# A change to a kernel

A Trainium2 kernel in raw Bass. Each change is traced through the code before it is run; then its result is given, and at the end why.

## The inputs

From the reference program:

~~~python
D_MODEL = 1024
BATCH = 1
SEQ = 128
DEPTH = 1
DEC_BATCH = 1
DEC_SEQ = 512
PAST_LEN = 128
GRID_W = 64
MLSTM_WIDTH = 1024
MLSTM_HEADS = 4
MLSTM_HEAD_DIM = MLSTM_WIDTH // MLSTM_HEADS
MLSTM_CHUNK = 64
S5_WIDTH = 512
S5_GROUP = 16
S5_GROUPS = S5_WIDTH // S5_GROUP
S5_STATE = 64
N_EXPERTS = 16
EXPERT_FF = 1536
CAPACITY_FACTOR = 2
N_DIRS = 2
N_MOD = 6
EPS = 1e-6
IN_SPLITS = [MLSTM_WIDTH, 2 * MLSTM_WIDTH, 3 * MLSTM_WIDTH, 4 * MLSTM_WIDTH,
             4 * MLSTM_WIDTH + 4 * MLSTM_HEADS,
             4 * MLSTM_WIDTH + 4 * MLSTM_HEADS + S5_WIDTH,
             4 * MLSTM_WIDTH + 4 * MLSTM_HEADS + S5_WIDTH + D_MODEL]
IN_COLS = 4 * MLSTM_WIDTH + 4 * MLSTM_HEADS + S5_WIDTH + 2 * D_MODEL
kernel_name = "hybrid_mlstm_s5_ec_diffusion_step"
~~~

The reference program's inputs, by name, type and shape:

~~~text
x_prompt: float32 [1, 128, 1024]
x_sample: float32 [1, 512, 1024]
state_mlstm_C: float32 [1, 1, 2, 4, 256, 256]
state_mlstm_n: float32 [1, 1, 2, 4, 256]
state_mlstm_m: float32 [1, 1, 2, 4]
state_s5_re: float32 [1, 1, 2, 32, 64]
state_s5_im: float32 [1, 1, 2, 32, 64]
c: float32 [1, 1024]
c_ctx: float32 [1024]
w_ada: float32 [1, 1024, 6144]
b_ada: float32 [1, 6144]
norm_mix: float32 [1, 1024]
norm_ffn: float32 [1, 1024]
w_in: float32 [1, 1024, 6672]
b_gate: float32 [1, 4, 4]
head_norm: float32 [1, 4, 256]
s5_a_re: float32 [1, 2, 32, 64]
s5_a_im: float32 [1, 2, 32, 64]
s5_log_dt: float32 [1, 2, 32]
s5_b_re: float32 [1, 32, 64, 16]
s5_b_im: float32 [1, 32, 64, 16]
s5_c_re: float32 [1, 2, 32, 16, 64]
s5_c_im: float32 [1, 2, 32, 16, 64]
s5_d: float32 [1, 512]
w_glu: float32 [1, 512, 512]
b_glu: float32 [1, 512]
w_pA: float32 [1, 1024, 1024]
w_pB: float32 [1, 512, 1024]
w_out: float32 [1, 1024, 1024]
w_router: float32 [1, 1024, 16]
b_router: float32 [1, 16]
w_e1: float32 [1, 16, 1024, 1536]
w_e3: float32 [1, 16, 1024, 1536]
w_e2: float32 [1, 16, 1536, 1024]
norm_final: float32 [1024]
~~~

## The kernel

This version passes the check below. Parts that the changes do not touch are left out, as marked.

~~~python
from contextlib import ExitStack
import numpy as np
import concourse.bass as bass
from concourse import mybir
F32 = mybir.dt.float32
F32R = mybir.dt.float32r
U32 = mybir.dt.uint32
I32 = mybir.dt.int32
ALU = mybir.AluOpType
ACT = mybir.ActivationFunctionType
AX = mybir.AxisListType
P = 128
D = 1024
KD = D // P
# ... lines 15 to 22 left out
JL, JC = LAT // L, CTX // L
J = JL + JC
NS_ = (JL + 1) + (JC + 1)
QG = 8
NQ = GN // QG
E, FF = 16, 1536
# ... lines 29 to 36 stand in the diff
C_Q, C_K, C_V, C_O, C_G = 0, MW, 2 * MW, 3 * MW, 4 * MW
C_U = C_G + 4 * H
C_GA = C_U + SW
C_GB = C_GA + D
NSLOT = 3
PC_C, PC_BADA, PC_NMIX, PC_NFFN, PC_NFIN, PC_HN, PC_BGLU, PC_BR = 0, 16, 64, 72, 80, 88, 96, 100
PC_N = 116
def bc(ap, shape):
    return ap.to_broadcast(shape)
class Chain:
    def __init__(self, eng, sem):
        self.eng, self.sem, self.n = eng, sem, 0
# ... lines 49 to 52 left out
def program(nc, ar, out):
    with ExitStack() as ctx:
        def sb(name, shape, dt=F32, stack=None):
            return (stack or ctx).enter_context(nc.sbuf_tensor(name, shape, dt))
        sems = {}
        def sem(name):
            if name not in sems:
                sems[name] = ctx.enter_context(nc.semaphore(name))
            return sems[name]
# ... lines 62 to 67 left out
        PS = [ctx.enter_context(nc.psum_tensor(f"bank{i}", [P, 512], F32)) for i in range(8)]
        par = sb("par", [P, PC_N])
        consts = sb("consts", [P, 3, P])
        ident, mask_f, mask_b = consts[:, 0, :], consts[:, 1, :], consts[:, 2, :]
        meanw = sb("meanw", [P, P])
        modT = sb("modT", [P, 48, 2])
        gain = sb("gain", [P, 2, KD, 2])
        xT = sb("xT", [P, KD, TOK])
        rsb = sb("rsb", [P, TOK])
        sq = sb("sq", [P, 2, TOK])
        gpar = sb("gpar", [H, 6])
        wr = sb("wr", [P, KD, E])
        hT = sb("hT", [P, KD, TOK])
# ... lines 81 to 116 left out
        landed, before, per_slot, last_in = [], [], [0] * NSLOT, [None] * NSLOT
        for c, (_, _, _, slot) in enumerate(plan):
# ... lines 119 to 123 left out
        def wslot(c):
            return W[:, plan[c][3], :].rearrange("p (k n) -> p k n", k=KD)
        def wslot_AB(c, kind):
            lo, kt = (0, KD) if kind == "A" else (KD * 256, 4)
# ... lines 128 to 140 left out
        def pe_ada(pe, c, bank):
            have_weights(pe, ada_at(c))
            for k in range(KD):
                g = 32 * (k % 4)
                mm = pe.matmul(PS[bank][g:g + 32, :], cs[:, k, :], wslot(ada_at(c))[:, k, :], start=(k < 4),
# ... lines 146 to 148 left out
            for n in range(4):
                mm = pe.matmul(PS[bank][:, 2 * n:2 * n + 2], adar[:, c % 2, n * P:(n + 1) * P], sel4[:],
                               start=True, stop=True)
            mm.then_inc(sem("ada_turned"), 1)
        def act_ada(act, c, bank):
            act.wait_ge(sem("ada_done"), c + 1)
            act.activation(adar[:, c % 2, :], PS[bank][:, :], ACT.Copy).then_inc(sem("ada_row"), 1)
        def dve_ada(dve, c, bank):
            dve.wait_ge(sem("ada_turned"), c + 1)
            dve.tensor_tensor(modT[:, 4 * c:4 * c + 4, :], PS[bank][:, 0:8].rearrange("p (n s) -> p n s", s=2),
                              bc(par[:, PC_BADA + 4 * c:PC_BADA + 4 * c + 4].unsqueeze(2), [P, 4, 2]),
                              ALU.add).then_inc(sem("mod_in"), 1)
        def dve_gain(dve, n, pc):
            return dve.scalar_tensor_tensor(gain[:, n], modT[:, 24 * n + 8:24 * n + 16, :], 1.0,
                                            bc(par[:, pc:pc + 8].unsqueeze(2), [P, KD, 2]), ALU.add, ALU.mult)
        MS = {0: (6, 7), 1: (0, 1), 2: (6, 7)}
        def pe_mean_square(pe, n):
            for k in range(KD):
                pe.wait_ge(sem("squares"), 8 * n + k + 1)
                pe.matmul(PS[MS[n][0]][:, 0:LAT], meanw[:], sq[:, k % 2, 0:LAT], start=(k == 0), stop=(k == 7))
                pe.matmul(PS[MS[n][1]][:, 0:CTX], meanw[:], sq[:, k % 2, LAT:TOK], start=(k == 0),
                          stop=(k == 7)).then_inc(sem("squares_summed"), 1)
        def act_square(act, n, k):
            if k >= 2:
                act.wait_ge(sem("squares_summed"), 8 * n + k - 1)
            act.activation(sq[:, k % 2, :], xT[:, k, :], ACT.Square).then_inc(sem("squares"), 1)
# ... lines 175 to 182 left out
        def dve_normalise(dve, n):
            dve.wait_ge(sem("rms"), n + 1)
            for k in range(KD):
                if k >= 2:
                    dve.wait_ge(sem("modulated"), 8 * n + k - 1)
                dve.tensor_tensor(sq[:, k % 2, :], xT[:, k, :], rsb[:], ALU.mult).then_inc(sem("normalised"), 1)
        def act_modulate(act, n, dst):
            for k in range(KD):
# ... lines 191 to 193 left out
                act.activation(dst[:, k, 0:LAT], sq[:, k % 2, 0:LAT], ACT.Identity,
                               scale=gain[:, n, k, 0:1], bias=modT[:, 24 * n + k, 0:1])
                act.activation(dst[:, k, LAT:TOK], sq[:, k % 2, LAT:TOK], ACT.Identity,
# ... lines 197 to 209 left out
        wg = sb("wg", [P, KD, 16], F32, s5)
        gbias = sb("gbias", [16, 1], F32, s5)
        cs = sb("cs", [P, KD, 32], F32, s5)
# ... lines 213 to 216 left out
        with ExitStack() as st:
            pw = sb("pw", [P, 2, L + 1, GN], F32, st)
            posT = spare[:, 0:KD * LAT].rearrange("p (k t) -> p k t", k=KD)
# ... lines 220 to 226 left out
            def _(sp):
                sp.dma_start(par[:], ar["par"]).then_inc(sem("par_in"), 16)
                sp.dma_start(s5p[:], ar["s5p"]).then_inc(sem("s5p_in"), 16)
                load_weights(sp, 1)
                sp.dma_start(consts[:], ar["consts"]).then_inc(sem("consts_in"), 16)
                load_weights(sp, 2)
                sp.dma_start(xT[:], ar["xT"]).then_inc(sem("x_in"), 16)
                sp.dma_start(posT[:], ar["posT"]).then_inc(sem("x_in"), 16)
                load_weights(sp, 3)
                sp.dma_start(s5bc[:], ar["s5bc"]).then_inc(sem("s5bc_in"), 16)
                load_weights(sp, 4)
                sp.dma_start(s5d[:], ar["s5d"]).then_inc(sem("small_in"), 16)
                sp.dma_start(gpar[:], ar["gpar"]).then_inc(sem("small_in"), 16)
                sp.dma_start(gbias[:], ar["gbias"]).then_inc(sem("small_in"), 16)
                sp.dma_start(wg[:].rearrange("p k n -> p (k n)"), ar["w_g"]).then_inc(sem("small_in"), 16)
                load_weights(sp, CH_U + 1)
                sp.wait_ge(sem("small_in"), 64)
            @block.gpsimd
            def _(pool):
# ... lines 246 to 251 left out
                wr = bc(t5[:, 7, :].unsqueeze(2), [P, GN, GC])
                wi = bc(t5[:, 8, :].unsqueeze(2), [P, GN, GC])
# ... lines 254 to 260 left out
                for t in range(NT):
                    pool.dma_start(ar["moe"][t * P:(t + 1) * P, :], zero[:]).then_inc(sem("moe_zero"), 16)
                pool.wait_ge(sem("moe_zero"), 16 * NT)
            @block.scalar
            def _(act):
# ... lines 266 to 268 left out
                act.activation(cs[:, :, 0:2], par[:, PC_C:PC_C + 16].rearrange("p (k s) -> p k s", s=2),
                               ACT.Silu).then_inc(sem("c_silu"), 1)
# ... lines 271 to 280 left out
                for k in range(KD):
# ... lines 282 to 288 left out
            def _(pe):
                pe.wait_ge(sem("c_silu"), 1)
                pe.wait_ge(sem("sel4_set"), 1)
                pe_ada(pe, 0, 0)
                pe_ada(pe, 1, 1)
                pe.wait_ge(sem("meanw_set"), 1)
                pe_mean_square(pe, 0)
                for c in (2, 3):
                    pe.wait_ge(sem("mod_in"), c - 1)
                    pe_ada(pe, c, c % 2)
            @block.vector
            def _(dve):
                v = chain(dve, "dve")
                dve.wait_ge(sem("consts_in"), 16)
                dve.tensor_reduce(sel4[:], ident.rearrange("p (g x) -> p x g", g=4)[:, 0:2, :], AX.X,
# ... lines 304 to 340 left out
                for m in (1, 2, 4):
                    cmul(pw[:, 0, m + 1:2 * m + 1, :], pw[:, 1, m + 1:2 * m + 1, :],
                         pw[:, 0, 1:m + 1, :], pw[:, 1, 1:m + 1, :],
                         bc(pw[:, 0, m:m + 1, :], [P, m, GN]), bc(pw[:, 1, m:m + 1, :], [P, m, GN]), t4(m))
# ... lines 345 to 364 left out
                for k in range(KD):
# ... lines 366 to 376 left out
        def turn_u(sp, m):
            sp.wait_ge(sem("u_copied"), m + 1)
            sp.dma_start(ar["u"][m * P:(m + 1) * P, :], sq[:, m % 2, :]).then_inc(sem(f"u_out{m % 2}"), 16)
# ... lines 380 to 382 left out
        def coefficients_in(eng, p, q):
# ... lines 384 to 387 left out
            pr, pi = (bc(pwd[:, r, :, g].rearrange("p i g -> p g i").unsqueeze(3), s) for r in range(2))
            br, bi = (bc(bb[:, r, g, :].unsqueeze(2), s) for r in range(2))
# ... lines 390 to 398 left out
        def coefficients_out(eng, p, q):
            g = slice(QG * q, QG * q + QG)
            s = [P, QG, L + 1, GC]
            pr, pi = (bc(pwc[:, r, :, g].rearrange("p i g -> p g i").unsqueeze(3), s) for r in range(2))
            br, bi = (bc(s5bc[:, 2 + r, g, :].unsqueeze(2), s) for r in range(2))
# ... lines 404 to 415 left out
        with ExitStack() as st:
# ... lines 417 to 422 left out
            uF = sq
# ... lines 424 to 427 left out
            def _(sp):
                sp.wait_ge(sem("gates_copied"), 2)
                for g in range(4):
                    sp.dma_start(G[:, g, :], g16[H * g:H * g + H, :]).then_inc(sem("gates_turned"), 16)
                for m in range(3):
                    turn_u(sp, m)
                load_weights(sp, CH_A + 1)
            @block.gpsimd
            def _(pool):
                p = chain(pool, "pool")
                coefficients_in(pool, p, 0)
                coefficients_out(pool, p, 0)
            @block.tensor
            def _(pe):
                for k in range(KD):
# ... lines 443 to 446 left out
                for m in range(4):
                    if m >= 2:
                        pe.wait_ge(sem("u_copied"), m - 1)
                    for k in range(KD):
# ... lines 451 to 462 left out
            def _(act):
# ... lines 464 to 467 left out
                def out_u(m):
# ... lines 469 to 473 left out
                    act.activation(dst[:, JL:J, :], PS[4 + m % 2][:, 0:CTX].rearrange("p (j i) -> p j i", i=L),
                                   ACT.Copy).then_inc(sem("u_copied"), 1)
# ... lines 476 to 519 left out
        with ExitStack() as st:
# ... lines 521 to 534 left out
            def _(sp):
                turn_u(sp, 3)
                sp.wait_ge(sem("m_ready"), 1)
                with nc.allow_non_contiguous_dma(reason="eight values"):
                    sp.dma_start(out["m"].rearrange("d h -> h d"), mrow[:]).then_inc(sem("m_out"), 16)
                sp.wait_ge(sem("m_out"), 16)
                for q in range(NQ):
                    sp.wait_ge(sem("lags_ready"), q + 1)
                    if q:
                        sp.wait_ge(sem("s5_y_done"), 2 * q)
                    for i in range(L):
                        sp.dma_start(T[GC * i:GC * i + GC, :, :],
                                     Kt[:, :, (L - 1 - i) * GC:(2 * L - 1 - i) * GC]).then_inc(sem("toeplitz_in"), 16)
                    load_weights(sp, CH_A + 2 * q + 3)
                sp.wait_ge(sem("xfin_ready"), NQ)
                for r in range(2):
                    sp.dma_start(out["s5"][r], xfin[:, r, :]).then_inc(sem("s5_out"), 16)
                sp.wait_ge(sem("s5_out"), 32)
            @block.tensor
            def _(pe):
# ... lines 555 to 573 left out
                def lags(q):
# ... lines 575 to 579 left out
                    for g in range(QG):
                        n = 4 * q + g // 2
                        bank = 6 + n % 2
# ... lines 583 to 586 left out
                        for d, (at, m0) in enumerate(((FW, 0), (BW, 1))):
                            for r in range(2):
                                mm = pe.matmul(PS[bank][0:GC, o + at:o + at + P], bbz[:, d, r, g, :],
                                               CA[:, r, g, m0:m0 + L, :], start=(k == 0 and g % 2 == 0), stop=(k == 3),
                                               skip_group_check=True)
# ... lines 592 to 618 left out
            def _(act):
                def turned_coefficients(q):
                    for b in range(4):
                        act.wait_ge(sem("cb_turned"), 4 * q + b + 1)
                        act.activation(CT[:, b // 2, 4 * (b % 2):4 * (b % 2) + 4, :].rearrange("p g j -> p (g j)"),
                                       PS[2 + b][:], ACT.Copy).then_inc(sem("ct_copied"), 1)
                def additions(q):
                    if q:
                        act.wait_ge(sem("xp_copied"), q)
                    for r in range(2):
                        for b in range(2):
# ... lines 630 to 635 left out
                            act.activation(V[B, r, gg, JL + 2:NS_], src[B, :, JL:J][:, :, ::-1],
                                           ACT.Copy).then_inc(sem("v_copied"), 1)
                turned_coefficients(0)
                additions(0)
                for q in range(NQ):
                    for b in range(4):
# ... lines 642 to 644 left out
                        act.activation(Kt[:, 2 * b:2 * b + 2, :].rearrange("p g x -> p (g x)"),
                                       PS[6 + b % 2][0:GC, 0:2 * (2 * L - 1) * GC],
                                       ACT.Copy).then_inc(sem("lags_copied"), 1)
# ... lines 648 to 660 left out
                    for b in range(2):
                        act.wait_ge(sem("s5_y_done"), 2 * q + b + 1)
                        c0 = (QG * q + 4 * b) * GC
                        act.activation(zC[:, :, c0:c0 + 4 * GC].rearrange("p i (g c) -> p g i c", c=GC),
                                       PS[b][0:J, :].rearrange("p (g i c) -> p g i c", g=4, i=L),
                                       ACT.Copy).then_inc(sem("z_copied"), 1)
# ... lines 667 to 750 left out
            def _(sp):
                sp.dma_start(wgl[:].rearrange("p k n -> p (k n)"), ar["w_glu"]).then_inc(sem("wglu_in"), 16)
                load_weights(sp, CH_H + NSLOT)
            @block.tensor
            def _(pe):
                for b in range(8):
                    if b >= 4:
                        pe.wait_ge(sem("z_in"), b - 3)
                    for i in range(4):
                        mm = pe.transpose(PS[b % 4][:, i * J:(i + 1) * J],
                                          zC[:, 4 * (b % 2) + i, (b // 2) * P:(b // 2 + 1) * P], ident[0:J, 0:J])
                    mm.then_inc(sem("z_turned"), 1)
                pe.wait_ge(sem("wglu_in"), 16)
                pe.wait_ge(sem("z_in"), 8)
                for m in range(4):
                    if m >= 2:
                        pe.wait_ge(sem("glu_sig"), m - 1)
                    for k in range(4):
                        w = wgl[:, k, m * P:(m + 1) * P]
                        pe.matmul(PS[4 + m % 2][:, :], w, zT[:, k, 0:LAT], start=(k == 0), stop=(k == 3))
                        mm = pe.matmul(PS[6 + m % 2][:, 0:CTX], w, zT[:, k, LAT:TOK], start=(k == 0), stop=(k == 3))
                    mm.then_inc(sem("glu_done"), 1)
            @block.scalar
            def _(act):
                act.wait_ge(sem("z_in"), 8)
                for m in range(4):
                    act.activation(gz[:, m, :], zT[:, m, :], ACT.Gelu_apprx_tanh).then_inc(sem("gelu"), 1)
                for m in range(4):
                    act.wait_ge(sem("glu_done"), m + 1)
                    if m >= 2:
                        act.wait_ge(sem("hb_ready"), m - 1)
                    b = par[:, PC_BGLU + m:PC_BGLU + m + 1]
                    act.activation(sg[:, m % 2, 0:LAT], PS[4 + m % 2][:, :], ACT.Sigmoid, bias=b)
                    act.activation(sg[:, m % 2, LAT:TOK], PS[6 + m % 2][:, 0:CTX], ACT.Sigmoid,
                                   bias=b).then_inc(sem("glu_sig"), 1)
            @block.vector
            def _(dve):
                for b in range(8):
                    dve.wait_ge(sem("z_turned"), b + 1)
                    dst = zT[:, b // 2, :].rearrange("p (j i) -> p i j", i=L)[:, 4 * (b % 2):4 * (b % 2) + 4, :]
                    dve.tensor_copy(dst, PS[b % 4][:, 0:4 * J].rearrange("p (i j) -> p i j", i=4)
                                    ).then_inc(sem("z_in"), 1)
                dve.wait_ge(sem("gelu"), 4)
                for m in range(4):
                    dve.wait_ge(sem("glu_sig"), m + 1)
                    dve.tensor_tensor(hbT[:, m, :], gz[:, m, :], sg[:, m % 2, :], ALU.mult).then_inc(sem("hb_ready"), 1)
        s5.close()
        haT = spare[:, 0:KD * TOK].rearrange("p (k t) -> p k t", k=KD)
        with ExitStack() as st:
# ... lines 800 to 822 left out
            def _(sp):
                for h in range(H):
                    if h:
                        sp.wait_ge(sem("pv_done"), 10 * h)
                    for d in range(2):
                        sp.dma_start(C0[:, 2 * d:2 * d + 2, :], Cn[h, d]).then_inc(sem("c0_in"), 16)
                    load_weights(sp, CH_H + 2 * h + 4)
                load_weights(sp, CH_M + NSLOT)
            @block.gpsimd
            def _(pool):
                for h in range(H):
                    pool.wait_ge(sem("co_ready"), 4 * (h + 1))
                    for d in range(2):
                        pool.dma_start(Cout[h, d], Co[:, 2 * d:2 * d + 2, :]).then_inc(sem("c_out"), 16)
                pool.wait_ge(sem("c_out"), 32 * H)
            @block.tensor
            def _(pe):
# ... lines 840 to 842 left out
                def proj_qk(h):
                    c = CH_H + 2 * h
                    have_weights(pe, c)
                    for m in range(4):
                        u = 9 * h + m
                        proj_wait(u)
                        for k in range(KD):
# ... lines 850 to 852 left out
                    for m in range(4):
                        for k in range(KD):
# ... lines 855 to 857 left out
                def proj_vo(h):
                    c = CH_H + 2 * h + 1
                    have_weights(pe, c)
                    for t in range(NT):
                        u = 9 * h + 4 + t
                        proj_wait(u)
                        for k in range(KD):
# ... lines 865 to 919 left out
                def turn(h):
                    b = h % 2
                    pe.wait_ge(sem("hn_ready"), h + 1)
                    for r, bank in enumerate((5, 3, 4)):
                        n = 2 if r < 2 else 1
                        for f in range(2):
                            for t in range(n):
                                o = (f * n + t) * P
                                mm = pe.transpose(PS[bank][:, o:o + P], hacc[:, 2 * r + t, f * P:(f + 1) * P], ident)
                        if r == 2:
                            for k in range(2):
                                o = (2 + k) * P
                                mm = pe.transpose(PS[bank][:, o:o + P], qk[:, b, 2 + k, LAT:TOK], ident)
# ... lines 933 to 951 left out
            def _(act):
                a = chain(act, "act")
                def out_qk(h):
                    for m in range(4):
                        u = 9 * h + m
                        act.wait_ge(sem("qk_done"), 5 * h + m + 1)
                        act.activation(qk[:, h % 2, m, 0:LAT], PS[u % 2][:, :], ACT.Copy,
                                       scale=DH ** -0.5 if m < 2 else 1.0).then_inc(sem("proj_copied"), 1)
                    act.wait_ge(sem("qk_done"), 5 * h + 5)
                    for x in range(2):
                        ins = act.activation(qk[:, h % 2, 2 * x:2 * x + 2, LAT:TOK],
                                             PS[2][:, 256 * x:256 * x + 256].rearrange("p (m t) -> p m t", m=2),
                                             ACT.Copy, scale=1.0 if x else DH ** -0.5)
                    ins.then_inc(sem("proj_copied"), 1)
                def out_vo(h):
                    for t in range(NT):
                        u = 9 * h + 4 + t
                        act.wait_ge(sem("vo_done"), NT * h + t + 1)
                        act.activation(vt[:, h % 2, t, 0:DH], PS[u % 2][:, 0:DH], ACT.Copy)
# ... lines 971 to 991 left out
                def inter(h):
                    for n in range(8):
# ... lines 994 to 997 left out
                        act.activation(Qs[:, d, :], PS[6 + d][:, 0:DH + 1], ACT.Copy,
                                       scale=colT[:, t, 2 + d, h:h + 1]).then_inc(sem("inter_ready"), 1)
                def finish(h):
                    act.wait_ge(sem("ms_inv"), h + 1)
                    act.activation(rs5[:], ssq[:], ACT.Sqrt).then_inc(sem("rs_ready"), 1)
                    for r, bank in enumerate((5, 3, 4)):
                        act.wait_ge(sem("h_turned"), 3 * h + r + 1)
                        w = 256 if r < 2 else P
                        for f in range(2):
                            ins = act.activation(haT[:, 2 * h + f, r * 256:r * 256 + w], PS[bank][:, f * w:(f + 1) * w],
                                                 ACT.Copy, scale=par[:, PC_HN + 2 * h + f:PC_HN + 2 * h + f + 1])
# ... lines 1009 to 1011 left out
                    for n in range(4):
                        act.wait_ge(sem("c_done"), 4 * h + n + 1)
                        act.activation(Co[:, n, :], PS[6 + n % 2][:, 0:DH + 1], ACT.Copy).then_inc(sem("co_ready"), 1)
# ... lines 1015 to 1025 left out
            def _(dve):
                v = chain(dve, "dve")
                def weigh(h):
                    dve.wait_ge(sem("m_spread"), h + 1)
                    for d, mask in enumerate((mask_f, mask_b)):
                        dve.tensor_tensor(negMd[:, d, 0:LAT].rearrange("p (s t) -> p s t", s=4),
                                          PS[3 + d][:, :].rearrange("p (s t) -> p s t", s=4),
                                          bc(mask.unsqueeze(1), [P, 4, P]), ALU.add)
# ... lines 1034 to 1080 left out
                dve.tensor_copy(selH[:], bc(ident[0:H, 0:H].unsqueeze(2), [H, H, P])).then_inc(sem("sel_ready"), 1)
# ... lines 1082 to 1087 left out
        for e in range(E + 1):
            for name in ("w1", "w3"):
                moe_pieces += [(name, e, c) for c in range(4) if e < E]
            moe_pieces += [("w2", e - 1, c) for c in range(4) if e]
        piece_at = {x: n for n, x in enumerate(moe_pieces)}
# ... lines 1093 to 1095 left out
        def ring(n):
            s = n % NR
# ... lines 1098 to 1100 left out
        def load_piece(sp, n):
            name, e, c = moe_pieces[n]
            sp.dma_start(ring(n), ar["w_e" + name[1]][e, c]).then_inc(sem(f"piece_in{n % NR}"), 16)
        with ExitStack() as st:
            mg = sb("mg", [P, KD, TOK], F32, st)
# ... lines 1106 to 1127 left out
            def _(sp):
                sp.dma_start(wr[:].rearrange("p k e -> p (k e)"), ar["w_router"]).then_inc(sem("wr_in"), 16)
                load_weights(sp, len(plan))
                sp.wait_ge(sem("parts_ready"), ends["B3"])
                for n in range(3):
                    load_piece(sp, n)
                sp.wait_ge(sem("parts_ready"), ends["O0"])
                load_piece(sp, 3)
                sp.wait_ge(sem("parts_ready"), ends["O1"])
                load_piece(sp, 4)
            @block.tensor
            def _(pe):
                for n, (kind, m, k) in enumerate(steps):
                    _, _, _, width, j0 = operands(n)
                    pe.wait_ge(sem("parts_ready"), n + 1)
                    for j in range(width // P):
                        for x in range(2):
                            bank = 2 * (j0 + j) + x
                            if k == 0:
                                if kind in "AB":
                                    pe.wait_ge(sem("gate_sig"), 8 * m + bank + 1)
                                elif kind == "O" and m:
                                    pe.wait_ge(sem("x2_ready"), j + 1)
                                elif m or kind == "O":
                                    pe.wait_ge(sem("branch_used"), 8 * (m - 1 if kind == "G" else 3) + bank + 1)
                            for i, (wp, ap) in enumerate(((w_h, a_h), (w_h, a_l), (w_l, a_h))):
                                mm = pe.matmul(PS[bank][:, 0:TH], wp[:, n % RING, j * P:(j + 1) * P],
# ... lines 1155 to 1160 left out
                for k in range(KD):
# ... lines 1162 to 1166 left out
            def _(act):
# ... lines 1168 to 1174 left out
                for n, (kind, m, k) in enumerate(steps):
# ... lines 1176 to 1181 left out
                    act.activation(a_h[:, n % RING, :], a_raw, ACT.Copy)
                    act.activation(w_h[:, n % RING, 0:width], w_raw, ACT.Copy).then_inc(sem("high_ready"), 1)
                    after_step(n, "G", sigmoids)
                for k in range(KD):
# ... lines 1186 to 1190 left out
            def _(dve):
# ... lines 1192 to 1229 left out
                    dve.tensor_tensor(w_l[:, n % RING, 0:width], w_raw, w_h[:, n % RING, 0:width].bitcast(F32),
                                      ALU.subtract).then_inc(sem("parts_ready"), 1)
                    after_step(n, "ABO", leave)
                leave("O", 1)
                dve_gain(dve, 1, PC_NFFN).then_inc(sem("gain_ready"), 1)
                dve_inverse_mean(dve, v, 1, tmp)
# ... lines 1236 to 1242 stand in the diff
            lgT = rsb[0:E, :]
            lg = sb("lg", [P, NT, E], F32, st)
            mx = sb("mx", [P, NT], F32, st)
            af = sb("af", [E, TOK], F32, st)
# ... lines 1247 to 1253 stand in the diff
            @block.sync
            def _(sp):
                for n in range(5, 8):
                    load_piece(sp, n)
                sp.wait_ge(sem("h2_out"), 16 * NT)
                for n in range(8, AHEAD_MOE):
                    load_piece(sp, n)
            @block.gpsimd
            def _(pool):
                for t in range(NT):
                    pool.wait_ge(sem("htok_ready"), t + 1)
                    pool.dma_start(ar["h2"][t * P:(t + 1) * P, :], token_rows(t)).then_inc(sem("h2_out"), 16)
                pool.wait_ge(sem("h2_out"), 16 * NT)
            @block.tensor
            def _(pe):
                pe.wait_ge(sem("lgT_ready"), 1)
                for t in range(NT):
                    mm = pe.transpose(PS[7][:, E * t:E * t + E], lgT[:, t * P:(t + 1) * P], ident[0:E, 0:E])
                mm.then_inc(sem("logits_turned"), 1)
                for t in range(NT):
                    if t >= 2:
                        pe.wait_ge(sem("htok_ready"), t - 1)
                    for k in range(KD):
                        mm = pe.transpose(PS[1 + 2 * (t % 2) + k // 4][:, (k % 4) * P:(k % 4 + 1) * P],
                                          hT[:, k, t * P:(t + 1) * P], ident)
                    mm.then_inc(sem("h2_turned"), 1)
                pe.wait_ge(sem("aff_ready"), 1)
                for t in range(NT):
# ... lines 1282 to 1290 stand in the diff
                act.activation(lg[:], lg[:], ACT.Exp).then_inc(sem("lg_exp"), 1)
                for t in range(NT):
                    act.wait_ge(sem("h2_turned"), t + 1)
                    for x in range(2):
                        ins = act.activation(token_rows(t)[:, x * 512:(x + 1) * 512], PS[1 + 2 * (t % 2) + x][:, :],
                                             ACT.Copy)
                    ins.then_inc(sem("htok_ready"), 1)
            @block.vector
            def _(dve):
# ... lines 1300 to 1304 left out
                v(dve.tensor_tensor(lg[:], PS[7][:, 0:NT * E].rearrange("p (t e) -> p t e", t=NT),
                                    bc(par[:, PC_BR:PC_BR + E].unsqueeze(1), [P, NT, E]), ALU.add))
                v(dve.tensor_reduce(mx[:], lg[:], AX.X, ALU.max))
                dve.tensor_tensor(lg[:], lg[:], bc(mx[:].unsqueeze(2), [P, NT, E]),
# ... lines 1309 to 1312 left out
                dve.tensor_tensor(lg[:], lg[:], bc(mx[:].unsqueeze(2), [P, NT, E]),
                                  ALU.mult).then_inc(sem("aff_ready"), 1)
                dve.wait_ge(sem("aff_turned"), 1)
                dve.tensor_copy(af[:, 0:LAT], PS[5][0:E, :])
                v(dve.tensor_copy(af[:, LAT:TOK], PS[6][0:E, 0:CTX]))
                for lo, hi, at, cap in ((0, LAT, 0, CAPL), (LAT, TOK, CAPL, CAPC)):
                    for o in range(at, at + cap, 8):
                        v(dve.max(topv[:, o:o + 8], af[:, lo:hi]))
# ... lines 1321 to 1344 stand in the diff
                for n in range(AHEAD_MOE, len(moe_pieces)):
                    sp.wait_ge(sem("piece_used"), n - NR + 1)
                    load_piece(sp, n)
            @block.gpsimd
            def _(pool):
                def gather(e):
                    if e >= 2:
                        pool.wait_ge(sem("x_turned"), e - 1)
                    pool.indirect_dma_start(out=xe[:, e % 2, :], out_offset=None, in_=ar["h2"][:, :],
                                            in_offset=bass.IndirectOffsetOnAxis(ap=gidx[:, e:e + 1], axis=0)
                                            ).then_inc(sem(f"xe_in{e % 2}"), 16)
                def scatter(e):
                    pool.wait_ge(sem("y_ready"), e + 1)
                    if e:
                        pool.wait_ge(sem(f"y_out{(e - 1) % 2}"), 16 * ((e - 1) // 2 + 1))
                    pool.indirect_dma_start(out=ar["moe"][:, :],
# ... lines 1361 to 1367 stand in the diff
                    if e + 3 < E:
                        gather(e + 3)
                    scatter(e)
                pool.wait_ge(sem("y_out0"), 16 * E // 2)
# ... lines 1372 to 1456 stand in the diff
                        take_x(e + 1)
# ... lines 1458 to 1496 stand in the diff
            yT = sb("yT", [P, KD, TOK], F32, st)
            tmp = sb("tmp9", [P, TOK], F32, st)
            block = st.enter_context(nc.Block())
            @block.sync
            def _(sp):
                for t in range(NT):
                    sp.dma_start(mt[:, t, :], ar["moe"][t * P:(t + 1) * P, :]).then_inc(sem("mt_in"), 16)
                for k in range(KD):
                    sp.wait_ge(sem("y_done"), k + 1)
                    sp.dma_start(out["yT"][:, k, :], yT[:, k, :]).then_inc(sem("yT_out"), 16)
                sp.wait_ge(sem("yT_out"), 16 * KD)
            @block.tensor
            def _(pe):
                pe.wait_ge(sem("mt_in"), 16 * NT)
                for k in range(KD):
                    if k >= 3:
                        pe.wait_ge(sem("x3_ready"), k - 2)
                    for t in range(NT):
                        dst = PS[k % 3][:, t * P:(t + 1) * P] if t < 4 else PS[3 + k % 3][:, 0:CTX]
                        mm = pe.transpose(dst, mt[:, t, k * P:(k + 1) * P], ident)
                    mm.then_inc(sem("moe_turned"), 1)
                pe_mean_square(pe, 2)
            @block.scalar
            def _(act):
                for k in range(KD):
                    act.wait_ge(sem("x3_ready"), k + 1)
                    act_square(act, 2, k)
                act_rms(act, 2, tmp)
            @block.vector
            def _(dve):
                v = chain(dve, "dve")
                for k in range(KD):
                    dve.wait_ge(sem("moe_turned"), k + 1)
                    dve.scalar_tensor_tensor(xT[:, k, 0:LAT], PS[k % 3][:, :], modT[:, 40 + k, 0:1], xT[:, k, 0:LAT],
                                             ALU.mult, ALU.add)
                    dve.scalar_tensor_tensor(xT[:, k, LAT:TOK], PS[3 + k % 3][:, 0:CTX], modT[:, 40 + k, 1:2],
                                             xT[:, k, LAT:TOK], ALU.mult, ALU.add).then_inc(sem("x3_ready"), 1)
                dve_inverse_mean(dve, v, 2, tmp)
                dve.wait_ge(sem("rms"), 3)
                for k in range(KD):
                    dve.scalar_tensor_tensor(yT[:, k, :], xT[:, k, :], par[:, PC_NFIN + k:PC_NFIN + k + 1], rsb[:],
                                             ALU.mult, ALU.mult).then_inc(sem("y_done"), 1)
# ... lines 1539 to 1549 left out
def kernel(**inputs):
# ... lines 1551 to 1554 left out
    both = lambda a: np.concatenate([a, a], 0)
# ... lines 1556 to 1590 left out
    for n, k, w in (("w_e1", 2, FF), ("w_e3", 2, FF), ("w_e2", 3, D)):
# ... lines 1592 to 1594 left out
    ar = {k: nc.dram_tensor(k + "_dram", a.shape, mybir.dt.from_np(a.dtype), kind="ExternalInput").ap()
          for k, a in arrays.items()}
    ar["moe"] = nc.dram_tensor("moe_dram", (TOK, D), F32, kind="Internal").ap()
    ar["u"] = nc.dram_tensor("u_dram", (SW, TOK), F32, kind="Internal").ap()
    ar["h2"] = nc.dram_tensor("h2_dram", (TOK, D), F32, kind="Internal").ap()
    shapes = {"yT": (P, KD, TOK), "Cn": (2, H, DH, DH + 1), "m": (2, H), "s5": (2, P, GN)}
# ... lines 1601 to 1609 left out
~~~

## The check

Each version is built for the chip and then run in the instruction-level simulator with its race detector on. The run must end, and the outputs must be finite and agree with the reference within bounds. A version can fail by a data race, a semaphore race, a deadlock, NaN or inf, wrong values, a read of memory that it has not written, or a refusal by the build. The simulator fills memory that was never written with NaN and refuses most reads of bytes that still belong to an earlier tile.

## Change 1, to the kernel above

~~~diff
--- before.py
+++ after.py
@@ -29,8 +29,7 @@
 CAPL, CAPC = 2 * LAT // E, 2 * CTX // E
 CAP = CAPL + CAPC
 NRAW = 3
-NG, TJ, NJ = 4, 32, 3
-FC = FF // NG
+NF = FF // P
 NR, PIECE, AHEAD_MOE = 10, 3072, 10
 EPS = 1e-6
 IN_COLS = 4 * MW + 4 * H + SW + 2 * D
@@ -1236,7 +1235,7 @@
                 dve_normalise(dve, 1)
         acts.close()
         moe = ctx.enter_context(ExitStack())
-        gvr = sb("gvr", [P, NJ, E], F32, moe)
+        gval = sb("gval", [CAP, E], F32, moe)
         gidx = sb("gidx", [CAP, E], I32, moe)
         ring_tail.append(sb("ring_tail", [P, NR - len(SLOTS), PIECE], F32, moe))
         with ExitStack() as st:
@@ -1247,7 +1246,6 @@
             topv = sb("topv", [E, CAP], F32, st)
             topi = sb("topi", [E, CAP], U32, st)
             topf = sb("topf", [E, CAP], F32, st)
-            topr = sb("topr", [E, NJ, NG, TJ], F32, st)
             block = st.enter_context(nc.Block())
             def token_rows(t):
                 return ring_tail[0][:, 3 + t // 3, (t % 3) * D:(t % 3 + 1) * D]
@@ -1282,9 +1280,8 @@
                     mm = pe.transpose(PS[5 + t // 4][0:E, (t % 4) * P:(t % 4 + 1) * P], lg[:, t, :], ident)
                 mm.then_inc(sem("aff_turned"), 1)
                 pe.wait_ge(sem("top_ready"), 1)
-                for j in range(NJ):
-                    pe.transpose(PS[7][:, E * j:E * j + E], topr[:, j].rearrange("e g t -> e (g t)"), ident[0:E, 0:E])
-                pe.transpose(PS[7][0:CAP, NJ * E:NJ * E + E], topf[:], ident[0:E, 0:E]).then_inc(sem("top_turned"), 1)
+                pe.transpose(PS[7][0:CAP, 0:E], topv[:], ident[0:E, 0:E])
+                pe.transpose(PS[7][0:CAP, E:2 * E], topf[:], ident[0:E, 0:E]).then_inc(sem("top_turned"), 1)
             @block.scalar
             def _(act):
                 act.wait_ge(sem("lg_shifted"), 1)
@@ -1321,24 +1318,20 @@
                         v(dve.max_index(topi[:, o:o + 8], topv[:, o:o + 8], af[:, lo:hi]))
                         if o + 8 < at + cap:
                             v(dve.match_replace(af[:, lo:hi], topv[:, o:o + 8], af[:, lo:hi], -1.0))
-                v(dve.memset(topr[:], 0.0))
                 v(dve.tensor_copy(topf[:], topi[:]))
-                for j in range(NJ):
-                    n = min(TJ, CAP - TJ * j)
-                    dve.tensor_copy(topr[:, j, :, 0:n], bc(topv[:, TJ * j:TJ * j + n].unsqueeze(1), [E, NG, n]))
                 dve.tensor_scalar(topf[:, CAPL:CAP], topf[:, CAPL:CAP], float(LAT), None,
                                   ALU.add).then_inc(sem("top_ready"), 1)
                 dve.wait_ge(sem("top_turned"), 1)
-                dve.tensor_copy(gvr[:].rearrange("p j e -> p (j e)"), PS[7][:, 0:NJ * E])
-                dve.tensor_copy(gidx[:], PS[7][0:CAP, NJ * E:NJ * E + E])
+                dve.tensor_copy(gval[:], PS[7][0:CAP, 0:E])
+                dve.tensor_copy(gidx[:], PS[7][0:CAP, E:2 * E])
         with ExitStack() as st:
             rows = hT[:].rearrange("p k t -> p (k t)")
             xe = rows[0:CAP, 0:2 * D].rearrange("p (b d) -> p b d", b=2)
             ys = rows[0:CAP, 2 * D:4 * D].rearrange("p (b d) -> p b d", b=2)
-            x = sb("x", [P, 2, KD, TJ * NG], F32, st)
-            sl = sq[:].rearrange("p a b -> p (a b)")[:, 0:NJ * FC].rearrange("p (j f) -> p j f", j=NJ)
-            hid = sb("hid", [P, NJ, FC], F32, st)
-            hidT = sb("hidT", [P, 2, NJ, FC], F32, st)
+            x = sb("x", [P, 2, KD, CAP], F32, st)
+            sl = sq[:].rearrange("p a b -> p (a b)")[:, 0:NF * CAP].rearrange("p (h n) -> p h n", h=2)
+            hid = sb("hid", [P, 2, NF, CAP], F32, st)
+            yT = sb("yT_e", [P, KD, CAP], F32, st)
             block = st.enter_context(nc.Block())
             @block.sync
             def _(sp):
@@ -1361,7 +1354,6 @@
                                             out_offset=bass.IndirectOffsetOnAxis(ap=gidx[:, e:e + 1], axis=0),
                                             in_=ys[:, e % 2, :], in_offset=None, compute_op=ALU.add
                                             ).then_inc(sem(f"y_out{e % 2}"), 16)
-                pool.memset(x[:, :, :, CAP:TJ * NG], 0.0).then_inc(sem("x_padded"), 1)
                 for e in range(3):
                     gather(e)
                 for e in range(E):
@@ -1372,85 +1364,87 @@
                 pool.wait_ge(sem("y_out1"), 16 * E // 2)
             @block.tensor
             def _(pe):
+                def have_piece(n):
+                    pe.wait_ge(sem(f"piece_in{n % NR}"), 16 * (n // NR + 1))
                 def turn_x(e):
                     pe.wait_ge(sem(f"xe_in{e % 2}"), 16 * (e // 2 + 1))
                     if e >= 3:
                         pe.wait_ge(sem("y_ready"), e - 2)
+                    if e:
+                        pe.wait_ge(sem("x_ready"), e)
                     for k in range(KD):
                         mm = pe.transpose(PS[6 + k // 4][:, (k % 4) * CAP:(k % 4 + 1) * CAP],
                                           xe[:, e % 2, k * P:(k + 1) * P], ident[0:CAP, 0:CAP])
                     mm.then_inc(sem("x_turned"), 1)
-                def have_piece(n):
-                    pe.wait_ge(sem(f"piece_in{n % NR}"), 16 * (n // NR + 1))
+                def turn_y(e):
+                    pe.wait_ge(sem("yT_ready"), e + 1)
+                    for d in range(KD):
+                        mm = pe.transpose(PS[6 + d // 4][0:CAP, (d % 4) * P:(d % 4 + 1) * P], yT[:, d, :], ident)
+                    mm.then_inc(sem("y_turned"), 1)
                 def up(name, e, bank):
                     for c in range(4):
                         n = piece_at[name, e, c]
                         have_piece(n)
                         w = ring(n)[:, 0:2 * FF].rearrange("p (k f) -> p k f", k=2)
                         for k in range(2):
-                            for j in range(NJ):
-                                for g in range(NG):
-                                    mm = pe.matmul(PS[bank + j][TJ * g:TJ * g + TJ, 0:FC],
-                                                   x[:, e % 2, 2 * c + k, TJ * j:TJ * j + TJ],
-                                                   w[:, k, FC * g:FC * g + FC], start=(c == 0 and k == 0),
-                                                   stop=(c == 3 and k == 1))
+                            for f in range(NF):
+                                mm = pe.matmul(PS[bank + f // 6][:, (f % 6) * CAP:(f % 6 + 1) * CAP],
+                                               w[:, k, f * P:(f + 1) * P], x[:, e % 2, 2 * c + k, :],
+                                               start=(c == 0 and k == 0 and f % 6 == 0), stop=(c == 3 and k == 1),
+                                               skip_group_check=True)
                         mm.then_inc(sem("piece_used"), 1)
-                        if name == "w1" and c == 1 and e + 1 < E:
+                        if name == "w1" and c == 0 and e >= 2:
+                            turn_y(e - 2)
+                        if name == "w1" and c == 2 and e + 1 < E:
                             turn_x(e + 1)
-                    return mm
-                def turn_hid(e):
+                def down(e):
                     pe.wait_ge(sem("hid_ready"), e + 1)
-                    for j in range(NJ):
-                        for b in range(3):
-                            mm = pe.transpose(PS[j][:, b * P:b * P + P], hid[:, j, b * P:b * P + P], ident)
-                    mm.then_inc(sem("hid_turned"), 1)
-                def down(e):
-                    pe.wait_ge(sem("hidT_ready"), e + 1)
                     if e:
-                        pe.wait_ge(sem("y_ready"), e)
-                    if e + 2 < E:
-                        pe.wait_ge(sem("x_ready"), e + 3)
+                        pe.wait_ge(sem("yT_ready"), e)
                     for c in range(4):
                         n = piece_at["w2", e, c]
                         have_piece(n)
                         w = ring(n)[:, 0:3 * D].rearrange("p (t d) -> p t d", t=3)
-                        for b in range(3):
-                            for j in range(NJ):
-                                for g in range(NG):
-                                    mm = pe.matmul(PS[6 + j // 2][TJ * g:TJ * g + TJ, 256 * (j % 2):256 * (j % 2) + 256],
-                                                   hidT[:, e % 2, j, b * P + TJ * c:b * P + TJ * c + TJ],
-                                                   w[:, b, 256 * g:256 * g + 256],
-                                                   start=(c == 0 and b == 0 and j != 1), stop=(c == 3 and b == 2),
-                                                   skip_group_check=True)
+                        for t in range(3):
+                            for d in range(KD):
+                                mm = pe.matmul(PS[4 + d // 4][:, (d % 4) * CAP:(d % 4 + 1) * CAP],
+                                               w[:, t, d * P:(d + 1) * P], hid[:, e % 2, 3 * c + t, :],
+                                               start=(c == 0 and t == 0 and d % 4 == 0), stop=(c == 3 and t == 2),
+                                               skip_group_check=True)
                         mm.then_inc(sem("piece_used"), 1)
-                        if c == 1 and e + 1 < E:
-                            turn_hid(e + 1)
+                        if e == E - 1 and c == 0:
+                            turn_y(e - 1)
                 turn_x(0)
                 for e in range(E):
                     pe.wait_ge(sem("x_ready"), e + 1)
                     if e:
-                        pe.wait_ge(sem("hidT_ready"), e)
+                        pe.wait_ge(sem("silu_ready"), e)
                     up("w1", e, 0)
                     if e:
                         pe.wait_ge(sem("hid_ready"), e)
-                    up("w3", e, 3)
+                    up("w3", e, 2)
                     if e:
                         down(e - 1)
-                    else:
-                        turn_hid(0)
                 down(E - 1)
+                turn_y(E - 1)
             @block.scalar
             def _(act):
                 def take_x(e):
                     act.wait_ge(sem("x_turned"), e + 1)
-                    if e == 0:
-                        act.wait_ge(sem("x_padded"), 1)
                     if e >= 2:
                         act.wait_ge(sem("piece_used"), piece_at["w3", e - 2, 3] + 1)
                     for y in range(2):
-                        ins = act.activation(x[:, e % 2, 4 * y:4 * y + 4, 0:CAP],
-                                             PS[6 + y][:, 0:4 * CAP].rearrange("p (k c) -> p k c", k=4), ACT.Copy)
+                        ins = act.activation(x[:, e % 2, 4 * y:4 * y + 4, :].rearrange("p k c -> p (k c)"),
+                                             PS[6 + y][:, 0:4 * CAP], ACT.Copy)
                     ins.then_inc(sem("x_ready"), 1)
+                def take_y(e):
+                    act.wait_ge(sem("piece_used"), piece_at["w2", e, 3] + 1)
+                    if e:
+                        act.wait_ge(sem("y_turned"), e)
+                    for y in range(2):
+                        ins = act.activation(yT[:, 4 * y:4 * y + 4, :].rearrange("p k c -> p (k c)"),
+                                             PS[4 + y][:, 0:4 * CAP], ACT.Copy)
+                    ins.then_inc(sem("yT_ready"), 1)
                 take_x(0)
                 for e in range(E):
                     if e + 1 < E:
@@ -1458,39 +1452,35 @@
                     act.wait_ge(sem("piece_used"), piece_at["w1", e, 3] + 1)
                     if e:
                         act.wait_ge(sem("hid_ready"), e)
-                    for j in range(NJ):
-                        ins = act.activation(sl[:, j, :], PS[j][:, 0:FC], ACT.Silu)
+                    for h in range(2):
+                        ins = act.activation(sl[:, h, :], PS[h][:, 0:6 * CAP], ACT.Silu)
                     ins.then_inc(sem("silu_ready"), 1)
-                    act.wait_ge(sem("hid_turned"), e + 1)
-                    if e >= 2:
-                        act.wait_ge(sem("piece_used"), piece_at["w2", e - 2, 3] + 1)
-                    for j in range(NJ):
-                        ins = act.activation(hidT[:, e % 2, j, :], PS[j][:, 0:FC], ACT.Copy)
-                    ins.then_inc(sem("hidT_ready"), 1)
-            @block.vector
-            def _(dve):
-                def take_y(e):
-                    dve.wait_ge(sem("piece_used"), piece_at["w2", e, 3] + 1)
-                    if e >= 2:
-                        dve.wait_ge(sem(f"y_out{e % 2}"), 16 * (e // 2))
-                    for j in range(NJ):
-                        n = min(TJ, CAP - TJ * j)
-                        for g in range(NG):
-                            ins = dve.tensor_scalar(ys[TJ * j:TJ * j + n, e % 2, 256 * g:256 * g + 256],
-                                                    PS[6 + j // 2][TJ * g:TJ * g + n, 256 * (j % 2):256 * (j % 2) + 256],
-                                                    gvr[TJ * g:TJ * g + n, j, e:e + 1], None, ALU.mult)
-                    ins.then_inc(sem("y_ready"), 1)
-                for e in range(E):
-                    dve.wait_ge(sem("silu_ready"), e + 1)
-                    dve.wait_ge(sem("piece_used"), piece_at["w3", e, 3] + 1)
-                    if e:
-                        dve.wait_ge(sem("hid_turned"), e)
-                    for j in range(NJ):
-                        ins = dve.tensor_tensor(hid[:, j, :], sl[:, j, :], PS[3 + j][:, 0:FC], ALU.mult)
-                    ins.then_inc(sem("hid_ready"), 1)
                     if e:
                         take_y(e - 1)
                 take_y(E - 1)
+            @block.vector
+            def _(dve):
+                def leave_y(e):
+                    dve.wait_ge(sem("y_turned"), e + 1)
+                    if e >= 2:
+                        dve.wait_ge(sem(f"y_out{e % 2}"), 16 * (e // 2))
+                    for h in range(2):
+                        ins = dve.tensor_scalar(ys[:, e % 2, 512 * h:512 * h + 512], PS[6 + h][0:CAP, :],
+                                                gval[:, e:e + 1], None, ALU.mult)
+                    ins.then_inc(sem("y_ready"), 1)
+                for e in range(E):
+                    if e >= 2:
+                        leave_y(e - 2)
+                    dve.wait_ge(sem("silu_ready"), e + 1)
+                    dve.wait_ge(sem("piece_used"), piece_at["w3", e, 3] + 1)
+                    if e >= 2:
+                        dve.wait_ge(sem("piece_used"), piece_at["w2", e - 2, 3] + 1)
+                    for h in range(2):
+                        ins = dve.tensor_tensor(hid[:, e % 2, 6 * h:6 * h + 6, :].rearrange("p f c -> p (f c)"),
+                                                sl[:, h, :], PS[2 + h][:, 0:6 * CAP], ALU.mult)
+                    ins.then_inc(sem("hid_ready"), 1)
+                leave_y(E - 2)
+                leave_y(E - 1)
         moe.close()
         with ExitStack() as st:
             mt = sb("mt", [P, NT, D], F32, st)
~~~

### Trace

**1. The hunks, in order.**
- Constants: `NG, TJ, NJ, FC` go and `NF = FF // P` = 12 comes. LAT is 512 and CTX is 128, so CAPL = 64, CAPC = 16, CAP = 80.
- `gvr` becomes `gval` [80, 16] and `topr` goes. The routing block transposes `topv` and `topf` into PS[7] columns 0:16 and 16:32.
- `x` becomes [P,2,8,80]. `sl` is a 960-float view of `sq` (1280 floats). `hid` is [P,2,12,80]. `hidT` goes and `yT` [P,8,80] comes.
- Pool: the `x_padded` memset goes.
- PE: weights become the stationary operand. w1 uses banks 0 and 1, w3 banks 2 and 3, down banks 4 and 5, and `turn_x` and the new `turn_y` share banks 6 and 7. `turn_hid` goes. New semaphores are `yT_ready` and `y_turned`.
- ACT: `take_y` copies banks 4 and 5 to `yT`.
- DVE: `leave_y` scales banks 6 and 7 into `ys`; `hid` is written double-buffered.

**2. Space and names.** `hid` plus `hidT` were 4608 + 9216 bytes; `hid` plus `yT` are now 7680 + 2560. `x` falls from 8192 to 5120. SBUF shrinks. No printed line still uses the removed constants; the host packing lines are left out. The waits on `x_padded`, `hid_turned` and `hidT_ready` disappear with their increments.

**3. Routing.** `topv` is read by the PE after `top_ready` 1, whose increment sits on the DVE `tensor_scalar` of `topf`, after the chained `max` steps. `topv[:]` is [16, 80] with `ident[0:E, 0:E]`, giving [80, 16], which fits `PS[7][0:CAP, 0:E]`. `gval` and `gidx` are filled after `top_turned` and used in the next block. Legal shapes, and all bytes written.

**4. Does the weight order still match?** Formerly `hidT[..., b*P + TJ*c ...]` carried row 384c + 128b + p against `w[:, b, ...]`. Now `hid[:, e % 2, 3 * c + t, :]` holds row 128(3c + t) + p, the same number. For w1, `2 * c + k` is unchanged. Arithmetic agrees.

**5. Accumulation groups.** In `up`, f = 0..5 fill columns 0:480 of one bank and f = 6..11 the next. Start is set only at c = k = 0, f % 6 = 0. By the Trainium skill's PSUM page that clears the written bits of the whole bank for the written quadrants, here all four. Then f = 1..5 find clear bits and overwrite, and later passes add. `down` does the same with d % 4 = 0 and 320 columns. Sums are right.

**6. Banks 0 to 5 and the buffers.**
- w1 of e waits `silu_ready` e, so ACT has read banks 0 and 1.
- w3 of e waits `hid_ready` e, so DVE has read banks 2 and 3.
- `down(e)` waits `yT_ready` e, so ACT has read banks 4 and 5.
- DVE writes `hid[:, e % 2]` after `piece_used` reaches w2 of e-2.
- ACT rewrites `sl` after `hid_ready` e.
- ACT rewrites `yT` after `y_turned` e, so `turn_y(e-1)` has read it.
- ACT rewrites `x[:, e % 2]` after w3 of e-2.

Each reuse has its wait.

**7. Does anything wait for ever?** PE e = 0: w1, `turn_x(1)`, w3. PE e = 1: w1, `turn_x(2)`, w3, `down(0)`. ACT e = 1: `take_x(2)`, silu(1), `take_y(0)`, which wants w2 of 0 and gets it from `down(0)`. PE e = 2: w1 c = 0, `turn_y(0)` with `yT_ready` 1, then at c = 2 `turn_x(3)`, wanting `y_ready` 1. DVE at e = 2 begins with `leave_y(0)`, which wants only `y_turned` 1. Gather(3) wants `x_turned` 2 and precedes scatter(0). A middle trip e = 8 has the same shape: `turn_y(6)`, `leave_y(6)` giving `y_ready` 7, `turn_x(9)` wanting 7. At the end, `turn_y(14)` wants `yT_ready` 15 from `take_y(14)`, which needs w2 of 14 and `y_turned` 14; `take_y(15)` needs `y_turned` 15. No cycle.

**8. Banks 6 and 7: who may overwrite whom?** Writers are `turn_x` and `turn_y`; readers are ACT `take_x` and DVE `leave_y`. Steady trip e:
- `turn_y(e-2)` follows the wait `x_ready` e+1 at the head of the trip, so `take_x(e)` has read the banks.
- `turn_x(e+1)` waits `y_ready` e-1, so `leave_y(e-2)` has read them.

The alternation holds while `turn_x` keeps coming. It stops after `turn_x(15)` in trip 14, which waited `y_ready` 13.

**9. The tail.** Trip 15: `turn_y(13)` after w1 c = 0, with no `turn_x(16)`. Then `down(14)`, then `down(15)`, which after c = 0 runs `turn_y(14)`. Is `leave_y(13)` finished by then? `down(15)` waits `hid_ready` 16; DVE at e = 15 issues `leave_y(13)` before the `hid` products, and its queue is strict FIFO, so the increment that makes 16 follows those reads. That overwrite is covered.

Next, `turn_y(15)` after `down(15)`. Its only wait is `pe.wait_ge(sem("yT_ready"), e + 1)`, i.e. 16. That comes from ACT `take_y(15)`, which waits `piece_used` for w2 of 15 and `y_turned` 15. `y_turned` 15 is raised by the PE's own `turn_y(14)`, not by DVE.

The reader of `turn_y(14)` is `leave_y(E - 2)` on DVE: it waits `y_turned` 15 and `y_out0` at 112, reads `PS[6 + h][0:CAP, :]`, and raises `y_ready` to 15. Only scatter(14) on Pool waits for 15; the PE's last `y_ready` wait was for 13.

Could a path through `hid_ready` close it? `hid_ready` ends at 16, before `leave_y(14)`. Through ACT? `take_y` never waits on `y_ready` or `y_out`. So nothing orders DVE's reads of banks 6 and 7 before the PE's transposes of expert 15 into the same partitions and columns.

**10. What the clash is.** `leave_y(14)` can also be held by the scatter of expert 12, so timing alone does not guarantee it is done. The PSUM page says a TensorE write and a VectorE read on one bank and quadrant are not arbitrated and raise a collision. Even without overlap in time the accesses are unordered, which a race detector looks at.

**11. Rest of the tail.** `leave_y(15)` waits `y_turned` 16 and `y_out1` 112; the `ys` slot of expert 13 is free by then. The drain waits are unchanged.

**12. Weighing.** One fault: `turn_y(15)` against `leave_y(14)` on PS[6] and PS[7], unordered on every schedule. Layout, accumulation, space and deadlock checks all came out clean. The forecast is a data race at the last expert, with wrong rows for expert 14 the consequence if the overwrite comes before or during the read.

Verdict before the run: it fails with a data race (chance of passing: 5 in 100).

### Result

The version failed with a data race.

~~~text
PsumBankConflict: PSUM bank conflict (core 0): PE WRITE(bank6) and the earlier DVE READ(bank6) both use PSUM bank 6, partitions 0-31, and nothing orders them: the earlier instruction is DVE instruction #1141 and engine PE is only synchronized with DVE instructions through #1140.
Prior Instruction I-13192 : DVE TensorScalarPtr wait:S[y_out0]>=112 out=[dt.float32@hT_set+2048:[[5120, 80], [1, 512]]] in=[dt.float32@bank6_set:[[512, 80], [1, 512]], dt.float32@gval_set+14:[[16, 80], [1, 1]]] op0=AluOpType.mult reverse0=False op1=AluOpType.bypass reverse1=False apply_transpose=False is_tensor_scalar_addr=False is_scalar_tensor_tensor=False is_tensor_tensor_scan=False negate_second_output=False 
Current Instruction I-12858 :  PE Matmult wait:S[yT_ready]>=16 out=[dt.float32@bank6_set:[[512, 80], [1, 128]]] in=[dt.float32@consts_set:[[384, 128], [1, 128]], dt.float32@yT_e_set:[[640, 128], [1, 80]]] start_tensor_calc=True stop_tensor_calc=True is_transpose=True tile_size=(128, 128) tile_position=(0, 0) 
~~~

## Trying a fix

Step 9 found this fault. The current PE `Matmult` waiting `yT_ready` 16 is the first transpose of `turn_y(15)`; the prior DVE #1141 waiting `y_out0` 112 is the `PS[6]` read in `leave_y(14)`, one instruction beyond the PE's synchronization through #1140.

~~~diff
--- before.py
+++ after.py
@@ -1379,4 +1379,6 @@
                 def turn_y(e):
                     pe.wait_ge(sem("yT_ready"), e + 1)
+                    if e:
+                        pe.wait_ge(sem("y_ready"), e)
                     for d in range(KD):
                         mm = pe.transpose(PS[6 + d // 4][0:CAP, (d % 4) * P:(d % 4 + 1) * P], yT[:, d, :], ident)
~~~

`turn_y(e)` now waits for `leave_y(e - 1)`, whose last increment follows both bank reads. At the tail, `y_ready` 15 needs `y_turned` 15 and the scatter of expert 12, neither of which needs `turn_y(15)`. `turn_y(14)` needs `y_ready` 14, raised before `hid_ready` 16. No cycle or allocation is added. The remaining risk is a later value mismatch that the race stopped the run from reaching. Chance of passing: 93 in 100.

The patched version passed the check.

The run confirms that with the wait in `turn_y` the version ends without a reported race or deadlock and with values in bounds; the patched version was not run on a chip. The patch cures the fault. For experts 1 to 14 the new wait repeats order that `turn_x` or `hid_ready` already gave; only `turn_y(15)` gains new order. It gives up overlap of that transpose with `leave_y(14)`, and nothing of the change.

## Why change 1 failed

The rule is that a PSUM bank and quadrant read on one engine and next written on another needs an order from the last read to that write; the Trainium skill's PSUM page says that a TensorE write and a VectorE read of one bank and quadrant are not arbitrated. Before the change, `down(e)` gave that order by waiting `y_ready` e. A chip could read wrong rows for expert 14: `leave_y(14)` can be held by the scatter of expert 12, so the overwrite can come before or during the read (not run).

The trace in hindsight. The forecast before the first run was right, and step 9 decided it by looking for a link from DVE back to the PE. Step 8's alternation and step 9's `hid_ready` 16 closure of `turn_y(14)` hold.

Step 2 set the host packing lines aside as left out; the patched version's pass supports the unchanged layout in the simulator. That pass also supports steps 4, 5 and 7 there: no other fault was reported with the one wait added.

To carry over. When two producers alternate on a PSUM bank and one of them carries the wait for the reader, check the last trips, where that producer no longer runs and the other follows itself.
